# A change to a kernel

A Trainium2 kernel in raw Bass. Each change is traced through the code before it is run; then its result is given, and at the end why.

## The inputs

From the reference program:

~~~python
D_MODEL = 2048
BATCH = 1
SEQ = 256
DEPTH = 2
N_MIXERS = 2
POOL_WINDOWS = (2, 4, 8, 16)
N_POOL_GROUPS = 4
POOL_GROUP_DIM = D_MODEL // N_POOL_GROUPS
ATTN_PATTERNS = ((128, 1), (512, 4), (2048, 16))
N_ATTN_GROUPS = 3
HEAD_DIM = 128
N_SLOTS = 8
GROUP_WIDTH = N_SLOTS * HEAD_DIM
QKV_WIDTH = 3 * N_ATTN_GROUPS * GROUP_WIDTH
BLOCK = 128
N_TOTAL_HEADS = N_ATTN_GROUPS * N_SLOTS
D_FF = 4 * D_MODEL
LN_EPS = 1e-5
DEEPNORM_ALPHA = (2 * DEPTH) ** 0.25
DEEPNORM_BETA = (8 * DEPTH) ** -0.25
N_POOL_LAYERS = (DEPTH + 1) // 2
N_ATTN_LAYERS = DEPTH // 2
DEPTH_2 = 1
MIX_WIDTH = D_MODEL
SSM_WIDTH = MIX_WIDTH // 2
SSM_GROUP = 16
SSM_GROUPS = SSM_WIDTH // SSM_GROUP
SSM_STATE = 64
DT_MIN = 1e-3
DT_MAX = 1e-1
QK_NOPE_DIM = 128
QK_ROPE_DIM = 64
V_HEAD_DIM = 128
MLA_WIDTH = MIX_WIDTH - SSM_WIDTH
MLA_HEADS = MLA_WIDTH // V_HEAD_DIM
Q_LORA_RANK = D_MODEL // 4
KV_LORA_RANK = D_MODEL // 8
ROPE_THETA = 10000.0
Q_BLOCK = 128
CONV_WIDTH = 3
RMS_EPS = 1e-6
def setup_inputs(seed=0):
    out = dict(first_inputs(seed))
    for name, value in second_inputs(seed + 1).items():
        if name != "x":
            out[name + "_2"] = value
    return out
def setup_inputs(seed=0):
    import zlib
    import numpy as np
    out = dict(_drawn_inputs(seed))
    spreads = {}
    factors = {'attn_norm_w_2': 3.322,
     'ssm_lambda_re_2': 200.0,
     'ssm_lambda_im_2': 32.088,
     'ssm_log_dt_2': 35.856,
     'ssm_b_re_2': 44.576,
     'ssm_b_im_2': 45.088,
     'ssm_c_re_2': 44.448,
     'ssm_c_im_2': 44.68,
     'ssm_b_glu_2': 3.357}
    for name, (base, spread) in spreads.items():
        noise = np.random.default_rng([zlib.crc32(name.encode()), seed]).standard_normal(out[name].shape)
        drawn = base * np.exp(spread * noise) if base else spread * noise
        out[name] = __import__('jax').numpy.asarray(drawn.astype(out[name].dtype))
    for name, factor in factors.items():
        out[name] = (out[name] * factor).astype(out[name].dtype)
    return out
~~~

## The kernel

This version passes the check below. Parts that the changes do not touch are left out, as marked.

~~~python
from contextlib import ExitStack
import concourse.bass as bass
from concourse import mybir
F32 = mybir.dt.float32
F32R = mybir.dt.float32r
I32 = mybir.dt.int32
ALU = mybir.AluOpType
ACT = mybir.ActivationFunctionType
AX = mybir.AxisListType
P = 128
T = 256
D = 2048
# ... lines 13 to 18 left out
N_HEADS = 8
N_GROUPS = 3
HD = 128
ROPE = 64
ALPHA = 4.0 ** 0.25
LN_EPS = 1e-5
RMS_EPS = 1e-6
ATTN_SCALE = HD ** -0.5
MLA_SCALE = (HD + ROPE) ** -0.5
POOL_WINDOWS = (2, 4, 8, 16)
PAD = 16
STEP = 4
ROUND = 8
# ... lines 32 to 37 stand in the diff
          ("mlp1", 32), ("mixer", 11), ("ffn", 33))
QUAD, N_QUADS = {}, 0
for _name, _n in STAGES:
    QUAD[_name] = N_QUADS
    N_QUADS += _n
BLOCK, _b = {}, 0
for _name, _n in (("pool_in", 4), ("pool_group", 4), ("mlp0", 16), ("mlp1", 16), ("proj", 4), ("ffn", 22)):
    BLOCK[_name] = _b
    _b += _n
UNITS, _u = {}, 4
# ... lines 48 to 88 left out
NORM = {n: i for i, (n, _) in enumerate(NORMS)}
PIECES = [max(1, t // 4) for _, t in NORMS]
PIECE0 = [sum(PIECES[:i]) for i in range(len(PIECES))]
GELU_LINE = 2.0 * (2.0 / 3.141592653589793) ** 0.5
GELU_CUBE = 0.044715 * GELU_LINE
V_BANKS = (1, 3, 4, 5)
LAST_ORDER = (12, 13, 14, 15, 6, 7, 8, 9, 0, 1, 2, 3, 4, 5, 10, 11)
V_ROW = N_GROUPS * HD
ATTN_WIDTHS = ((4 * V_ROW,) * 4, (CW,) * 4, (CW, CW, 16, 16))
QK_BANK = (2, 3, 0, 1, 2, 3)
# ... lines 99 to 106 stand in the diff
FILL = {c: n for n, c in enumerate([("glu", i) for i in range(4)] + [("out_ssm", i) for i in range(4)]
                                  + [("out_mla", i) for i in range(4)])}
class Steps:
    def __init__(self, eng, sem):
        self.eng, self.sem, self.n, self.it, self.per = eng, sem, 0, None, 0
    def __call__(self, ins):
        ins.then_inc(self.sem, 1)
        self.n += 1
    def settle(self):
        if self.it is None:
# ... lines 117 to 125 left out
def build(nc, x_t, x_rows, gain_rows, weights, ssm_compact, ssm_skip, features, consts, dist_table, ssm_lam, positions, out):
    with ExitStack() as ctx:
# ... lines 128 to 220 left out
        y_mix = at("y_mix", 24, [P, 8, T])
# ... lines 222 to 226 left out
        gelu_tmp = at("gelu_tmp", 65, [P, 8, T])
        gelu_hi = at("gelu_hi", 73, [P, 8, T], F32R)
        gelu_lo = at("gelu_lo", 81, [P, 8, T], F32R)
# ... lines 230 to 239 left out
        ps = ctx.enter_context(nc.psum_tensor("ps", [P, 8, 512], F32))
# ... lines 241 to 290 left out
        drive_done, state_copied, scan_done, scan_rest_done, y_done, y_ready = (
            sem(n) for n in ("drive_done", "state_copied", "scan_done", "scan_rest_done", "y_done", "y_ready"))
        x_tail_free, mla_sq, mla_var, mla_root = sem("x_tail_free"), sem("mla_sq"), sem("mla_var"), sem("mla_root")
        ssm_sq, ssm_var, ssm_root, ssm_high, ssm_low, y_other = (sem(n) for n in ("ssm_sq", "ssm_var", "ssm_root", "ssm_high", "ssm_low", "y_other"))
        gelu_sq, gelu_arg, gelu_sig, gelu_ready, gelu_hi_ready, gelu_lo_ready, glu_sig, gated = (
            sem(n) for n in ("gelu_sq", "gelu_arg", "gelu_sig", "gelu_ready", "gelu_hi_ready", "gelu_lo_ready", "glu_sig", "gated"))
# ... lines 297 to 329 left out
        def scan_steps(eng, step, tmp, first, n, j0, j1):
            pairs = slice(first, first + n)
# ... lines 332 to 334 left out
        def scan_levels(eng, step, tmp, first, n):
            pairs = slice(first, first + n)
# ... lines 337 to 340 left out
        def scan_carry(eng, step, tmp, first, n):
            m, pairs = ROUND - 1, slice(first, first + n)
            sv, shape = scan_view(pairs), [P, n, m, m]
            fa, fb = (tmp[:, i, 0:n * m * m].rearrange("p (s j b) -> p s j b", j=m, b=m) for i in range(2))
            for r, (pa, pb, o) in enumerate(((pow_re, pow_im, ALU.subtract), (pow_im, pow_re, ALU.add))):
# ... lines 346 to 355 left out
        def scan_shift(eng, step, first, n):
            pairs = slice(first, first + n)
# ... lines 358 to 367 left out
        def copy_y(op, hf, n, rest, low=None):
            a, k = n // 4, n % 4
            banks, tiles = (slice(4, 6), slice(0, 4)) if hf == 0 else (slice(6, 7), slice(4, 6)) if (rest if low is None else low) else (slice(7, 8), slice(6, 8))
            src = ps[32 * k:32 * k + 32, banks, :].rearrange("p n (c a x) -> p (n c) a x", c=2, a=4)[:, :, a].rearrange(
                "p c (j b) -> p c j b", j=ROUND)
            dst = y_mix[32 * a:32 * a + 32, tiles, :].rearrange("p c (b j k) -> p c k j b", j=ROUND, k=STEP)[:, :, k]
            return op(dst, src, *rest)
        @block.sync
        def _(sp):
# ... lines 377 to 384 left out
            for p in range(4):
# ... lines 386 to 389 left out
                elif p < 3:
# ... lines 391 to 444 left out
            def load_mixer(i0, i1):
                for kind, i in MIXER[i0:i1]:
# ... lines 447 to 466 left out
            for h in range(2):
                c = slice(1024 * h, 1024 * h + 1024)
                sp.wait_ge(tok_y, 2 * h + 2)
                sp.dma_start(ov[:, 0, c], out_rows[:, 0, c]).then_inc(out_landed, 16)
            for nb in (1, 3):
                c = slice(512 * nb, 512 * nb + 512)
# ... lines 473 to 476 left out
        def _(act):
# ... lines 478 to 485 left out
            def norm_square(name, src, p):
# ... lines 487 to 489 left out
                act.activation(norm_tmp(name)[:, p * w:p * w + w, :], src[:, p * w:p * w + w, :],
                               ACT.Square).then_inc(norm_sq, 1)
# ... lines 492 to 494 left out
            def norm_root(name):
# ... lines 496 to 498 left out
                act.activation(std[:], norm_ps(name), ACT.Sqrt, scale=1.0 / (NORMS[k][1] * P), bias=ccol("rms_eps")).then_inc(norm_std, 1)
# ... lines 500 to 510 left out
            def x_piece(name, y, tt, p):
# ... lines 512 to 516 left out
                for i in range(4):
                    k = 4 * p + i
                    o, turned_x = y[:, p, i, :], ps[:, TURNED_IN[name][tt][p], i * P:i * P + P]
                    if bias is None:
                        ins = act.activation(o, turned_x, ACT.Copy, scale=fcol(gain, g0 + k))
                    else:
                        ins = act.activation(o, turned_x, ACT.Identity, scale=fcol(gain, g0 + k), bias=fcol(bias, b0 + k))
# ... lines 524 to 564 left out
            def table_out(j, last=False):
# ... lines 566 to 570 left out
                for i in range(STEP):
                    rows = slice(32 * i, 32 * i + 32)
# ... lines 573 to 586 left out
            def mlp(name, tables=False):
                q0, b0, h0 = QUAD[name], BLOCK[name], HIDDEN[name]
                n = FF // HID
                def activate(g):
# ... lines 591 to 593 left out
                    act.activation(hid[:], hid[:], ACT.Square).then_inc(hidden_ready, 1)
# ... lines 595 to 631 left out
            for p in range(1, 4):
                x_high(p)
                c = slice(512 * p, 512 * p + 512)
# ... lines 635 to 640 left out
            for p in range(3):
                c = slice(512 * p, 512 * p + 512)
# ... lines 643 to 710 left out
            act.activation(rope_wave[:], rope_wave[:], ACT.Sin, scale=ccol("sign")).then_inc(trig_ready, 1)
# ... lines 712 to 727 left out
            def exps(h):
                act.wait_ge(shift_ready, h + 1)
                act.activation(score[:, :, 0:128], score[:, :, 0:128], ACT.Exp, bias=row_max[:, 0:1], scale=ATTN_SCALE,
                               accum_out=row_den[:, 0:1])
                act.activation(score[:, :, 128:384], score[:, :, 128:384], ACT.Exp, bias=row_max[:, 1:2], scale=ATTN_SCALE,
                               accum_out=row_den[:, 1:2]).then_inc(exp_done, 1)
            def attn_head(h):
# ... lines 735 to 737 left out
                if h:
                    exps(h - 1)
# ... lines 740 to 754 left out
            exps(N_HEADS - 1)
# ... lines 756 to 762 left out
            def row_squares(tt):
                act.wait_ge(rows_biased, 4 * tt + 4)
                act.activation(xn[:, tt, :], resid[:, tt, :], ACT.Square, accum_out=row_square[:, tt:tt + 1]).then_inc(rows_squared, 1)
            def square_root(tt):
                act.wait_ge(rows_squared, tt + 1)
                act.activation(row_std[:, tt:tt + 1], row_square[:, tt:tt + 1], ACT.Sqrt, scale=1.0 / D, bias=ccol("rms_eps")).then_inc(tok_std, 1)
# ... lines 769 to 774 left out
            for nb in range(4):
                act.activation(row_block(xn, 0, nb), row_block(resid, 0, nb), ACT.Copy, scale=row_rstd[:, 0:1]).then_inc(tok_xc, 1)
# ... lines 777 to 789 left out
            def hi_mixer(i0, i1):
                for c in MIXER[i0:i1]:
                    hi_of(*c)
# ... lines 793 to 811 left out
            def y_copies(hf, n0, n1, last):
                act.wait_ge(y_done, hf + 1)
                for n in range(n0, n1):
                    ins = copy_y(act.activation, hf, n, (ACT.Copy,))
                if last:
                    ins.then_inc(y_ready, 1)
            stage("attn2", 0)
            hi_mixer(4, 7)
            stage("attn2", 1)
            hi_mixer(7, 8)
            copy_u(0)
            hi_mixer(8, 10)
            for i in range(4):
                copy_state(i)
            hi_mixer(10, 12)
            copy_u(1)
            hi_mixer(12, 14)
            for i in range(4, 8):
                copy_state(i)
            hi_mixer(14, 16)
            copy_in(2)
            hi_mixer(16, 18)
            act.wait_ge(x_tail_free, 1)
            y_copies(0, 0, 4, False)
# ... lines 836 to 840 left out
            hi_mixer(18, 19)
            y_copies(0, 4, 6, False)
            norm_high("q", cq_hi)
            y_copies(0, 6, 8, False)
            norm_root("kv")
            y_copies(0, 8, 13, False)
            norm_high("kv", ckv_hi)
            y_copies(0, 13, 16, True)
            def copy_q(h):
                act.wait_ge(m_q, h + 1)
                act.activation(m_buf(h, 0, 1), half(0, 0), ACT.Copy).then_inc(m_q_copied, 1)
            def copy_kv(h):
                wait_used(act, *PLACE["mla", h])
                act.activation(m_buf(h, 2, 3), half(1, 0), ACT.Copy).then_inc(m_kv_copied, 1)
# ... lines 855 to 860 left out
            def exps(h):
                act.wait_ge(m_shift, h + 1)
                act.activation(m_prob_buf[:, 0:128], m_prob_buf[:, 0:128], ACT.Exp, bias=m_max[:, 0:1], scale=MLA_SCALE,
                               accum_out=m_den[:, 0:1])
                act.activation(m_prob_buf[:, 128:384], m_prob_buf[:, 128:384], ACT.Exp, bias=m_max[:, 1:2], scale=MLA_SCALE,
                               accum_out=m_den[:, 1:2]).then_inc(m_exp, 1)
            def copy_turned_mla(h):
                act.wait_ge(m_turned, h + 1)
                act.activation(m_turned_buf[:, 0:384], ps[:, 3, 0:384], ACT.Copy).then_inc(m_pt, 1)
            def copy_out(h):
                act.wait_ge(m_out, h + 1)
                act.activation(mla_out[:, h, :], half(4, 0), ACT.Copy).then_inc(m_out_copied, 1)
# ... lines 873 to 879 stand in the diff
            def glu_gate(i):
                n = FILL["glu", i]
                wait_used(act, *PLACE["glu", i])
# ... lines 883 to 893 stand in the diff
                    ins = act.activation(ssm_hi[:, k, :], y_mix[:, k, :], ACT.Copy, scale=fcol("ssm_out_norm_w_2", k))
                ins.then_inc(ssm_high, 1)
            def mla_high(h):
                if h == 0:
                    wait_used(act, *PLACE["glu", 3])
                act.wait_ge(m_out_copied, h + 1)
                act.activation(mla_hi[:, h, :], mla_out[:, h, :], ACT.Copy, scale=fcol("mla_out_norm_w_2", h)).then_inc(norm_hi, 1)
            y_copies(1, 0, 2, False)
            copy_q(0)
            y_copies(1, 2, 4, False)
# ... lines 904 to 951 stand in the diff
            act.activation(ssm_std[:], ps[:, 5, 0:2], ACT.Sqrt, scale=1.0 / (8 * P), bias=ccol("gated_eps")).then_inc(ssm_root, 1)
            for g in range(4, N_HEADS):
                mla_high(g)
            hi_mixer(33, 37)
            act.wait_ge(mla_var, 1)
            act.activation(mla_std[:], ps[:, 5, 2:4], ACT.Sqrt, scale=1.0 / (8 * P), bias=ccol("rms_eps")).then_inc(mla_root, 1)
            hi_mixer(37, 44)
            tail("ffn2", "rms_eps", y_x, QUAD["ffn"])
            q0, b0, h0, n = QUAD["ffn"], BLOCK["ffn"], HIDDEN["ffn"], FF2 // HID
            def conv_first(g, half_):
# ... lines 962 to 964 left out
                for nt in range(4):
                    i = g * 4 + (half_ * (FF2 // P) + nt)
                    ins = act.activation(conv[:, 4 * half_ + nt, :], up_sum[:, half_, nt, :], ACT.Identity,
                                         scale=fcol("ffn_conv_w_2", i + 2 * (2 * FF2 // P)), bias=fcol("ffn_conv_b_2", i))
# ... lines 969 to 999 left out
            for nb in (0, 2):
                o = row_block(out_rows, 1, nb)
                act.activation(o, o, ACT.Copy, scale=row_rstd[:, 1:2]).then_inc(final_scaled, 1)
            for nb in (0, 2):
                act.wait_ge(final_scaled, nb // 2 + 1)
                c = slice(512 * nb, 512 * nb + 512)
                act.dma_start(ov[:, 1, c], out_rows[:, 1, c]).then_inc(out_landed, 16)
        @block.vector
        def _(dve):
            step = Steps(dve, dve_steps)
            def lo1(q, s, width=CW):
                dve.wait_ge(hi_ready, q * SLOTS + (s + 1))
                dve.tensor_tensor(wlo[:, s, 0:width], raw[:, s, 0:width], whi[:, s, 0:width].bitcast(F32),
                                  ALU.subtract).then_inc(lo_ready, 1)
# ... lines 1014 to 1020 left out
            def norm(name, gain, src, dst_hi, dst_lo):
# ... lines 1022 to 1028 left out
                def lo(p):
                    dve.wait_ge(norm_hi, LO0[name] + p + 1)
                    a = slice(p * w, p * w + w)
                    dve.tensor_tensor(dst_lo[:, a, :], y[:, a, :], dst_hi[:, a, :].bitcast(F32), ALU.subtract).then_inc(norm_lo, 1)
# ... lines 1033 to 1043 left out
            def add_half(tt, nb, bank, sem_, value, scale=None):
                r = row_block(resid, tt, nb)
                if scale is None:
                    ins = dve.tensor_tensor(r, r, ps[:, bank, :], ALU.add)
                else:
                    ins = dve.scalar_tensor_tensor(out=r, in0=ps[:, bank, :], scalar=scale[:, tt:tt + 1], in1=r, op0=ALU.mult, op1=ALU.add)
# ... lines 1050 to 1073 left out
            def normalise(name, tt):
                open_rstd(name, tt)
                for nb in range(4):
# ... lines 1077 to 1079 left out
                    else:
                        ins = dve.tensor_scalar(x, x, row_mv[:, tt, 0:1], r, ALU.subtract, ALU.mult)
                    ins.then_inc(tok_xc, 1)
            def x_low(name, y, tt, p):
                dve.wait_ge(norm_hi, LO0[name] + 4 * tt + p + 1)
                o = slice(4 * p, 4 * p + 4), slice(tt * P, tt * P + P)
                dve.tensor_tensor(xlo[:, o[0], o[1]], y[:, p], xhi[:, o[0], o[1]].bitcast(F32), ALU.subtract).then_inc(norm_lo, 1)
            def tail(name, last, sem_, base, y, q, widths=(CW,) * 4, none=False, scale=None):
                rms, n = GAIN[name][2] is None, len(last)
                def add_last(i):
                    nb, banks, place, _ = last[i]
                    wait_used(dve, *place)
                    add_half(1, nb, banks[1], sem_, base + n + i + 1, scale)
                for i, (nb, banks, _, done) in enumerate(last):
                    dve.wait_ge(tail_done, done)
                    add_half(0, nb, banks[0], sem_, base + i + 1, scale)
# ... lines 1096 to 1104 left out
                elif n == 2:
# ... lines 1106 to 1160 left out
            def mlp(name):
                q0, h0 = QUAD[name], HIDDEN[name]
                n = FF // HID
                def split(g, hi=hid_hi, lo=hid_lo):
                    dve.wait_ge(hidden_hi, g + (h0 + 1))
                    dve.tensor_tensor(lo[:], hid[:], hi[:].bitcast(F32), ALU.subtract).then_inc(hidden_lo, 1)
# ... lines 1167 to 1186 left out
            def reduce_angle(out_, angle, tmp, turns, quarter, right):
# ... lines 1188 to 1197 left out
                ts(tmp, tmp, magic, None, ALU.subtract)
# ... lines 1199 to 1203 left out
            def x_low_first(p):
                a = slice(4 * p, 4 * p + 4)
                dve.wait_ge(x_hi_ready, p + 1)
                dve.tensor_tensor(xlo[:, a, :], x_in[:, a, :], xhi[:, a, :].bitcast(F32), ALU.subtract).then_inc(x_lo_ready, 1)
            x_low_first(0)
            for s in range(SLOTS):
                dve.wait_ge(piece_hi, s + 1)
                dve.tensor_tensor(wlo[:, s, 0:512], raw[:, s, 0:512], whi[:, s, 0:512].bitcast(F32), ALU.subtract).then_inc(piece_lo, 1)
            lr, li, dt = lam[:, 0, :], lam[:, 1, :], par[:, 0, :]
            for p in range(1, 4):
                x_low_first(p)
                c = slice(512 * p, 512 * p + 512)
                for s in range(SLOTS):
# ... lines 1217 to 1220 left out
                    dve.tensor_tensor(wlo[:, s, c], raw[:, s, c], whi[:, s, c].bitcast(F32),
                                      ALU.subtract).then_inc(piece_lo if p < 3 else lo_ready, 1)
            for p in range(3):
                c = slice(512 * p, 512 * p + 512)
                dve.wait_ge(piece_hi, 12 + p + 1)
                dve.tensor_tensor(wlo[:, :, c], raw[:, :, c], whi[:, :, c].bitcast(F32), ALU.subtract)
            for s in range(SLOTS):
                dve.wait_ge(hi_ready, SLOTS + s + 1)
                dve.tensor_tensor(wlo[:, s, 1536:CW], raw[:, s, 1536:CW], whi[:, s, 1536:CW].bitcast(F32), ALU.subtract).then_inc(lo_ready, 1)
# ... lines 1230 to 1242 left out
            def parameters():
# ... lines 1244 to 1246 left out
                step(dve.tensor_scalar(n_re, a_re, 1.0, None, ALU.subtract))
# ... lines 1248 to 1256 left out
                op(z_im, z_im, tmp, ALU.subtract)
# ... lines 1258 to 1276 left out
            def pooled_mean(g):
                dve.wait_ge(summed, g + 1)
                res = (win_a if (4 - g) % 2 else win_b)[:, :, PAD:PAD + T]
                dve.scalar_tensor_tensor(out=res, in0=res, scalar=1.0 / POOL_WINDOWS[3 - g], in1=u_pad[:, g, :, PAD:PAD + T],
                                         op0=ALU.mult, op1=ALU.subtract).then_inc(pooled, 1)
            def pooled_low(g):
                dve.wait_ge(pooled_hi, g + 1)
                res = win_a if (4 - g) % 2 else win_b
                dve.tensor_tensor(pool_lo[g % 3][:], res[:, :, PAD:PAD + T], pool_hi[g % 3][:].bitcast(F32),
                                  ALU.subtract).then_inc(pooled_lo, 1)
# ... lines 1287 to 1294 left out
            def mixed_low(g):
                grp = 3 - g
                dve.wait_ge(y_hi, g + 1)
                dve.tensor_tensor(xlo[:, 4 * grp:4 * grp + 4, :], u_pad[:, g, :, PAD:PAD + T],
                                  xhi[:, 4 * grp:4 * grp + 4, :].bitcast(F32), ALU.subtract).then_inc(y_lo, 1)
# ... lines 1300 to 1334 left out
            for nb in range(3):
# ... lines 1336 to 1340 left out
                elif nb == 1:
# ... lines 1342 to 1376 left out
            def head_low(h):
                dve.wait_ge(head_hi, h + 1)
                dve.tensor_tensor(heads_lo[:, bass.ds(h, 1), :].rearrange("p a t -> p (a t)"), half(7, 0),
                                  heads_hi[:, bass.ds(h, 1), :].rearrange("p a t -> p (a t)").bitcast(F32), ALU.subtract).then_inc(head_lo, 1)
# ... lines 1381 to 1426 left out
            def gain_block(tt, nb):
                r = row_block(resid, tt, nb)
                step(dve.scalar_tensor_tensor(out=r, in0=r, scalar=row_mv[:, tt, 0:1], in1=row["mlp1_g"][:, 512 * nb:512 * nb + 512],
                                              op0=ALU.subtract, op1=ALU.mult))
# ... lines 1431 to 1478 left out
            def lo_mixer(i0, i1):
                for c in MIXER[i0:i1]:
                    lo1(*PLACE[c], MIXER_WIDTH[c[0]] if c[0] in MIXER_WIDTH else CW)
# ... lines 1482 to 1495 left out
            def rope_head(h):
                dve.wait_ge(m_q, h + 1)
                dve.tensor_tensor(m_buf(h, 1, 2), half(5 if h else 2, 0), rope_wave[:], ALU.mult).then_inc(rope_ready, 1)
            def softmax_in(h):
                dve.wait_ge(m_score, h + 1)
                step(dve.tensor_tensor(m_prob_buf[:, 0:384], ps[:, 2, 0:384], ccol("causal"), ALU.add))
                step.settle()
                step(dve.tensor_reduce(m_max[:, 0:1], m_prob_buf[:, 0:128], AX.X, ALU.max))
                step(dve.tensor_reduce(m_max[:, 1:2], m_prob_buf[:, 128:384], AX.X, ALU.max))
                step.settle()
                dve.tensor_scalar(m_max[:], m_max[:], -MLA_SCALE, None, ALU.mult).then_inc(m_shift, 1)
            def softmax_out(h):
                dve.wait_ge(m_exp, h + 1)
                step(dve.reciprocal(m_den[:], m_den[:]))
                step.settle()
                dve.tensor_scalar(m_prob_buf[:, 0:128], m_prob_buf[:, 0:128], m_den[:, 0:1], None, ALU.mult)
                dve.tensor_scalar(m_prob_buf[:, 128:384], m_prob_buf[:, 128:384], m_den[:, 1:2], None, ALU.mult).then_inc(m_prob, 1)
# ... lines 1513 to 1530 stand in the diff
                dve.sem_inc(fill_free, 1)
                dve.scalar_tensor_tensor(out=y_mix[:, a, :], in0=gate_out[:, a, :], scalar=1.0, in1=y_mix[:, a, :],
                                         op0=ALU.add, op1=ALU.mult).then_inc(gated, 1)
            def gated_low(i):
                dve.wait_ge(ssm_high, i + 1)
                for k in range(2 * i, 2 * i + 2):
                    ins = dve.scalar_tensor_tensor(out=ssm_lo[:, k, :], in0=y_mix[:, k, :], scalar=fcol("ssm_out_norm_w_2", k),
                                                   in1=ssm_hi[:, k, :].bitcast(F32), op0=ALU.mult, op1=ALU.subtract)
                ins.then_inc(ssm_low, 1)
# ... lines 1540 to 1543 left out
            def add_ssm(nb):
                wait_used(dve, *PLACE["out_ssm", 2 * nb + 1])
                for tt in range(2):
                    r = row_block(resid, tt, nb)
                    ins = dve.scalar_tensor_tensor(out=r, in0=ps[:, fill_bank("out_ssm", nb) + tt, :], scalar=ssm_rstd[:, tt:tt + 1], in1=r,
                                                   op0=ALU.mult, op1=ALU.add)
                ins.then_inc(fill_free, 1)
            def mla_low(h):
                dve.wait_ge(norm_hi, LO0["mla"] + h + 1)
                dve.scalar_tensor_tensor(out=mla_lo[:, h, :], in0=mla_out[:, h, :], scalar=fcol("mla_out_norm_w_2", h),
                                         in1=mla_hi[:, h, :].bitcast(F32), op0=ALU.mult, op1=ALU.subtract).then_inc(norm_lo, 1)
            lo_mixer(4, 8)
            lo_mixer(8, 10)
# ... lines 1557 to 1559 left out
            lo_mixer(10, 11)
            steps_of(0, 4, 7)
            lo_mixer(11, 12)
            steps_of(0, 7, 8)
            scan_levels(dve, step, scan_tmp, 0, SCAN_DVE)
            lo_mixer(12, 13)
            close_scan(0)
            lo_mixer(13, 14)
            dve.wait_ge(state_copied, 7)
            steps_of(1, 1, 3)
            lo_mixer(14, 15)
            steps_of(1, 3, 6)
            lo_mixer(15, 16)
            steps_of(1, 6, 8)
            lo_mixer(16, 17)
            scan_levels(dve, step, scan_tmp, 16, SCAN_DVE)
            close_scan(1)
            wave_k()
            norm("q", "mla_q_norm_w_2", mix_in[:, 0:4, :], cq_hi, cq_lo)
            lo_mixer(17, 18)
            norm("kv", "mla_kv_norm_w_2", mix_in[:, 4:6, :], ckv_hi, ckv_lo)
            rope_k()
            dve.wait_ge(y_done, 2)
            for n in range(8):
# ... lines 1584 to 1617 stand in the diff
                mla_low(g)
            ssm_scale()
            add_ssm(0)
            lo_mixer(33, 34)
            for g in range(4, N_HEADS):
                mla_low(g)
            add_ssm(1)
            lo_mixer(34, 36)
            for nb in range(2, 4):
                lo_mixer(32 + 2 * nb, 34 + 2 * nb)
# ... lines 1628 to 1631 left out
            for nb in range(2):
                lo_mixer(40 + 2 * nb, 42 + 2 * nb)
# ... lines 1634 to 1645 left out
            tail("ffn2", last, fill_free, FILL["out_mla", 2], y_x, QUAD["ffn"], scale=mla_rstd)
# ... lines 1647 to 1662 left out
            def group(g, q, q_up, adds, last=False):
# ... lines 1664 to 1678 left out
                def split(hi, lo):
                    dve.wait_ge(hidden_hi, g + (h0 + 1))
                    dve.tensor_tensor(lo[:], hid[:], hi[:].bitcast(F32), ALU.subtract).then_inc(hidden_lo, 1)
# ... lines 1682 to 1732 left out
        def _(pool):
# ... lines 1734 to 1765 left out
            with pool.Fori(0, JOBS) as j:
# ... lines 1767 to 1769 left out
                for e in range(2):
                    tile = bass.ds(j * 2 + e, 1)
                    def product(first, table, n, both, wide):
# ... lines 1773 to 1780 left out
                        for g in range(2):
                            rows = slice(64 * g, 64 * g + 64)
# ... lines 1783 to 1814 left out
                step(pool.tensor_scalar(hop[:, n, 2, :], hop[:, n, 1, :], -1.0, None, ALU.mult))
                step.settle()
            pool.sem_inc(powers_ready, 1)
            rest = 16 - SCAN_DVE
            for hf in range(2):
                first = 16 * hf + SCAN_DVE
                pool.wait_ge(state_copied, 4 * hf + 4)
                scan_steps(pool, step, rest_tmp, first, rest, 1, ROUND)
                scan_levels(pool, step, rest_tmp, first, rest)
                for s0 in range(0, rest, 2):
# ... lines 1825 to 1830 stand in the diff
                step(pool.tensor_tensor(ssm_tmp[:, a, :], y_mix[:, a, :], y_mix[:, a, :], ALU.mult))
                step.settle()
                if i:
                    step(pool.tensor_tensor(ssm_tmp[:, 0:2, :], ssm_tmp[:, 0:2, :], ssm_tmp[:, a, :], ALU.add))
                    step.settle()
            pool.tensor_tensor(ssm_tmp[:, 0, :], ssm_tmp[:, 0, :], ssm_tmp[:, 1, :], ALU.add).then_inc(ssm_sq, 1)
            for h in range(N_HEADS):
                o = mla_out[:, h, :]
                pool.wait_ge(m_out_copied, h + 1)
                step(pool.tensor_tensor(mla_square[:] if h else mla_sum[:], o, o, ALU.mult))
# ... lines 1841 to 1848 left out
        def _(pe):
# ... lines 1850 to 1859 left out
            def tile(o, s, off, stride, kts, xh, xl, x_ready=None):
                for k in range(kts):
                    if x_ready is not None and k % 4 == 0:
                        pe.wait_ge(x_ready[0], x_ready[1] + k // 4 + 1)
                    c = slice(off + k * stride, off + k * stride + P)
                    ins = three(o, whi[:, s, c], wlo[:, s, c], xh[:, k, :], xl[:, k, :], k == 0, k == kts - 1)
                return ins
            def wide_high(q, s, o, ks):
                for k in ks:
                    c = slice(k * P, k * P + P)
                    ins = pe.matmul(o, whi[:, s, c], x_pair[:, k].rearrange("p h t -> p (h t)"), start=k == 0, stop=False)
                return ins
            def wide_low(q, s, o, ks):
                for k in ks:
                    c = slice(k * P, k * P + P)
# ... lines 1875 to 1888 left out
            def rows_first(name, q, width, between):
                for tt in range(2):
                    o, t = ps[:, ROWED_IN[name] + tt, 0:width], slice(tt * P, tt * P + P)
                    for p in range(4):
# ... lines 1893 to 1906 left out
                        elif p == 2:
# ... lines 1908 to 1915 left out
            def rows_mixed(name, q, width, between):
                def place(tt):
                    return ps[:, ROWED_IN[name] + tt, 0:width], slice(tt * P, tt * P + P)
# ... lines 1919 to 1959 left out
            def quad_tile(q, set_, s, slot, n_used, x_ready=None, order=range(DT), free=False):
                chunk(q, slot)
                o = block_ps(set_)[:, s, :]
                for n, k in enumerate(order):
                    if x_ready is not None and n % 4 == 0:
                        pe.wait_ge(x_ready[0], x_ready[1] + n // 4 + 1)
                    c = slice(k * P, k * P + P)
# ... lines 1967 to 1984 left out
            def rows_tile(o, s, tt, kts, xh, xl, first, last, j0=0):
                t = slice(tt * P, tt * P + P)
                for j, k in enumerate(kts, j0):
                    c = slice(j * 512, j * 512 + 512)
# ... lines 1989 to 1992 left out
            def turn_x(name, src, tt):
                for nb in range(4):
                    pe.wait_ge(tok_xc, 8 * TURNED[name] + 4 * tt + nb + 1)
                    for i in range(4):
                        c = slice(512 * nb + i * P, 512 * nb + i * P + P)
# ... lines 1998 to 2065 left out
            for p in range(4):
                for s in range(SLOTS):
# ... lines 2068 to 2088 left out
                    elif s == SLOTS - 1:
# ... lines 2090 to 2126 left out
            def v_part(h, j):
# ... lines 2128 to 2131 left out
                for tt in range(2):
                    o, t = ps[:, tt, 0:V_ROW], slice(tt * P, tt * P + P)
                    for k in range(4 * j, 4 * j + 4):
                        c = slice((k - 4 * j) * V_ROW, (k - 4 * j + 1) * V_ROW)
# ... lines 2136 to 2139 left out
            def qk(h, n):
                if n in (2, 3):
                    pe.wait_ge(v_ready, h + 1)
                elif 6 * h + n > 1:
# ... lines 2144 to 2215 left out
            for tt in range(2):
                for s in range(SLOTS):
# ... lines 2218 to 2226 left out
                    elif s % 2:
# ... lines 2228 to 2290 left out
            def project_q(h):
                q, s = PLACE["mla", h]
                chunk(q, s)
                if h:
                    pe.wait_ge(m_q_copied, h)
                if h >= 2:
                    pe.wait_ge(rope_ready, h + 1)
                for j in range(2):
                    ins = tile(half((0, 5 if h else 2)[j], 0), s, j * P, 256, 4, cq_hi, cq_lo)
                ins.then_inc(m_q, 1)
            def project_k(h):
                q, s = PLACE["mla", h]
                tile(half(1, 0), s, 1024, P, 2, ckv_hi, ckv_lo).then_inc(chunk_used, 1)
            def project_v():
# ... lines 2305 to 2307 left out
                for i in range(4):
                    nb, tt = i // 2, i % 2
                    if i == 2:
                        pe.wait_ge(y_ready, 1)
                    o, t = ps[:, V_BANKS[i], :], slice(tt * P, tt * P + P)
                    for k in range(2):
                        c = slice(1024 * k + 512 * nb, 1024 * k + 512 * nb + 512)
# ... lines 2315 to 2318 left out
            def mla_scores(h):
                pe.wait_ge(m_q_copied, h + 1)
                pe.wait_ge(m_kv_copied, h + 1)
                pe.wait_ge(rope_ready, h + 2)
                q, waved_q, k = m_buf(h, 0, 1), m_buf(h, 1, 2), m_buf(h, 2, 3)
                for qt in range(2):
                    o = ps[:, 2, 128 * qt:128 + 256 * qt]
                    t, keys = slice(qt * P, qt * P + P), slice(0, P + P * qt)
                    pe.matmul(o, q[:, t], k[:, keys], start=True, stop=False)
                    ins = pe.matmul(o, waved_q[:, t], k_rope[:, keys], start=False, stop=True)
                ins.then_inc(m_score, 1)
            def mla_turn(h):
                pe.wait_ge(m_prob, h + 1)
                for b in range(3):
                    ins = pe.transpose(ps[:, 3, b * P:(b + 1) * P], m_prob_buf[:, b * P:(b + 1) * P], ccol("ident"))
                ins.then_inc(m_turned, 1)
            def mla_mix(h):
                pe.wait_ge(m_pt, h + 1)
                pt, c = m_turned_buf, slice(h % 4 * HD, h % 4 * HD + HD)
                v = [v_all[2 * (h // 4) + tt][:, c] for tt in range(2)]
                pe.matmul(ps[:, 4, 0:128], v[0], pt[:, 0:128], start=True, stop=True)
                pe.matmul(ps[:, 4, 128:256], v[0], pt[:, 128:256], start=True, stop=False)
                pe.matmul(ps[:, 4, 128:256], v[1], pt[:, 256:384], start=False, stop=True).then_inc(m_out, 1)
            def fill_glu(i, j):
                n = FILL["glu", i]
                q, s = PLACE["glu", i]
                if j == 0:
                    if i == 0:
                        pe.wait_ge(y_ready, 2)
                        pe.wait_ge(y_other, 1)
                    if n >= 2:
                        pe.wait_ge(fill_free, n - 1)
                    chunk(q, s)
                ins = tile(half(6 + n % 2, j), s, j * P, 256, 8, gelu_hi, gelu_lo, (gelu_lo_ready, 0) if i + j == 0 else None)
                if j:
                    ins.then_inc(chunk_used, 1)
            def out_rows_tile(kind, i, tt):
                hi, lo = (ssm_hi, ssm_lo) if kind == "out_ssm" else (mla_hi, mla_lo)
                k0 = 4 * (i % 2)
                return rows_tile(ps[:, fill_bank(kind, i // 2) + tt, :], PLACE[kind, i][1], tt, range(k0, k0 + 4), hi, lo, i % 2 == 0, i % 2 == 1)
            def out_ready(kind, i):
# ... lines 2360 to 2364 left out
                        pe.wait_ge(m_kv_copied, N_HEADS)
                elif i % 2 == 0 and n != 6:
                    pe.wait_ge(fill_free, 4 if n == 4 else 5 if n == 7 else n - 1)
                if i < 2 and kind == "out_ssm":
                    pe.wait_ge(ssm_low, 2 * i + 2)
                elif i < 2:
                    pe.wait_ge(norm_lo, LO0["mla"] + 4 * i + 4)
            def out_fill(kind, i, tt):
                if tt == 0:
                    out_ready(kind, i)
# ... lines 2375 to 2385 stand in the diff
                for tt in range(2):
                    ins = pe.matmul(ps[:, 5, tt:tt + 1], ssm_tmp[:, 0, tt * P:tt * P + P], ones[:, 0:1], start=True, stop=True)
                ins.then_inc(ssm_var, 1)
            def mla_squares():
                pe.wait_ge(ssm_root, 1)
                pe.wait_ge(mla_sq, 1)
                for tt in range(2):
                    ins = pe.matmul(ps[:, 5, 2 + tt:3 + tt], mla_sum[:, tt * P:tt * P + P], ones[:, 0:1], start=True, stop=True)
                ins.then_inc(mla_var, 1)
            pe.wait_ge(norm_lo, LO0["q"] + 1)
            project_q(0)
            pe.wait_ge(norm_lo, LO0["kv"] + 1)
            project_v()
            pe.wait_ge(v_copied, 1)
# ... lines 2400 to 2426 stand in the diff
            out_fill("out_ssm", 3, 1)
            mla_squares()
            for i in range(4, 8):
                for tt in range(2):
                    out_fill("out_ssm", i, tt)
            for i in range(4):
                for tt in range(2):
                    out_fill("out_mla", i, tt)
            for tt in range(2):
                for i in range(4, 8):
# ... lines 2437 to 2443 left out
                    elif i % 2:
# ... lines 2445 to 2491 left out
def pack_weights(i):
# ... lines 2493 to 2535 left out
    chunks = {"proj": np.concatenate([rows(w[:, 0:512]), columns(w[:, 512:1792]), columns(np.concatenate([w[:, 1792:1856], w[:, 1824:1856], w[:, 1792:1824]], axis=1))]), "mla": mla,
              "glu": columns(i["ssm_w_glu_2"][0], 8), "out_ssm": blocks(w_out[0:1024]), "out_mla": blocks(w_out[1024:2048]),
              "v": ukv[:, :, :, 1].transpose(1, 0, 2, 3).reshape(1, P, CW)}
    parts += [np.stack([chunks[kind][n] for kind, n in MIXER]), ffn(i["ffn_w_up_2"][0], i["ffn_w_down_2"][0])]
    return np.concatenate(parts)
def pack_ssm(i):
    import numpy as np
    compact, skip = np.zeros((P, PAIRS, 4, 16), np.float32), np.zeros((PAIRS, STEP, 32, STEP, 32), np.float32)
    for n, part in enumerate(("re", "im")):
        b, c = i[f"ssm_b_{part}_2"][0].reshape(PAIRS, P, 16), i[f"ssm_c_{part}_2"][0].transpose(0, 2, 1).reshape(PAIRS, P, 16)
# ... lines 2546 to 2582 left out
~~~

## The check

Each version is built for the chip and then run in the instruction-level simulator with its race detector on. The run must end, and the outputs must be finite and agree with the reference within bounds. A version can fail by a data race, a semaphore race, a deadlock, NaN or inf, wrong values, a read of memory that it has not written, or a refusal by the build. The simulator fills memory that was never written with NaN and refuses most reads of bytes that still belong to an earlier tile.

## Change 1, to the kernel above

~~~diff
--- before.py
+++ after.py
@@ -32,6 +32,7 @@
 PAIRS = 32
 JOBS = 16
 SCAN_DVE = 12
+Y_ACT = 11
 WARM = 20
 TWO_PI = 6.283185307179586
 STAGES = (("pool_in", 4), ("pool_group", 1), ("pool_out", 4), ("mlp0", 32), ("attn", 24), ("attn_out", 2),
@@ -99,8 +100,8 @@
 MIXER = [("proj", i) for i in range(15)] + [("v", 0)]
 for _i in range(8):
     MIXER.append(("mla", _i))
-    if 3 <= _i <= 6:
-        MIXER.append(("glu", _i - 3))
+    if 4 <= _i <= 7:
+        MIXER.append(("glu", _i - 4))
 MIXER += [("out_ssm", i) for i in range(8)] + [("out_mla", i) for i in range(8)]
 PLACE = {c: (QUAD["mixer"] + i // SLOTS, i % SLOTS) for i, c in enumerate(MIXER)}
 MIXER_WIDTH = {"mla": 1280}
@@ -873,7 +874,7 @@
             def gelu(hf):
                 act.wait_ge(gelu_arg, hf + 1)
                 t = gelu_tmp[:, 4 * hf:4 * hf + 4, :]
-                act.activation(t, t, ACT.Tanh, scale=0.5).then_inc(gelu_sig, 1)
+                act.activation(t, t, ACT.Tanh, scale=0.5 * GELU_CUBE).then_inc(gelu_sig, 1)
             def gelu_high(hf):
                 act.wait_ge(gelu_ready, hf + 1)
                 act.activation(gelu_hi[:, 4 * hf:4 * hf + 4, :], y_mix[:, 4 * hf:4 * hf + 4, :], ACT.Copy).then_inc(gelu_hi_ready, 1)
@@ -883,11 +884,9 @@
                 for j in range(2):
                     ins = act.activation(gate_out[:, 2 * i + j, :], half(6 + n % 2, j), ACT.Tanh, scale=0.25, bias=fcol("ssm_b_glu_2", 2 * i + j))
                 ins.then_inc(glu_sig, 1)
-            def gelu_square(hf):
-                act.wait_ge(y_ready, 1 + hf)
-                if hf:
-                    act.wait_ge(y_other, 1)
-                act.activation(gelu_tmp[:, 4 * hf:4 * hf + 4, :], y_mix[:, 4 * hf:4 * hf + 4, :], ACT.Square, scale=GELU_CUBE ** 0.5).then_inc(gelu_sq, 1)
+            def gelu_square():
+                act.wait_ge(y_ready, 1)
+                act.activation(gelu_tmp[:, 0:4, :], y_mix[:, 0:4, :], ACT.Square).then_inc(gelu_sq, 1)
             def gated_high(i):
                 act.wait_ge(gated, i + 1)
                 for k in range(2 * i, 2 * i + 2):
@@ -904,48 +903,58 @@
             copy_v_all(0)
             y_copies(1, 4, 6, False)
             copy_v_all(1)
-            gelu_square(0)
+            gelu_square()
             copy_v_all(2)
             y_copies(1, 6, 7, False)
             copy_v_all(3)
             copy_kv(0)
             hi_mixer(19, 20)
+            gelu(0)
             copy_q(1)
-            y_copies(1, 7, 16, True)
+            y_copies(1, 7, Y_ACT, True)
             exps(0)
             copy_kv(1)
-            gelu(0)
+            copy_q(2)
             copy_turned_mla(0)
-            copy_q(2)
-            gelu_square(1)
             copy_out(0)
-            gelu(1)
             exps(1)
             copy_kv(2)
-            gelu_high(0)
+            hi_mixer(20, 21)
             copy_q(3)
             copy_turned_mla(1)
+            gelu(1)
+            gelu_high(0)
+            copy_out(1)
+            exps(2)
+            copy_kv(3)
+            hi_mixer(21, 22)
+            copy_q(4)
+            copy_turned_mla(2)
             gelu_high(1)
-            hi_mixer(20, 21)
-            copy_out(1)
-            hi_mixer(21, 22)
-            for h in range(2, N_HEADS):
-                exps(h)
-                if h < N_HEADS - 1:
-                    copy_kv(h + 1)
-                if 3 <= h <= 6:
-                    glu_gate(h - 3)
+            copy_out(2)
+            exps(3)
+            hi_mixer(22, 23)
+            copy_kv(4)
+            copy_q(5)
+            hi_mixer(23, 24)
+            for h in range(3, N_HEADS - 1):
                 copy_turned_mla(h)
+                glu_gate(h - 3)
+                copy_out(h)
+                exps(h + 1)
                 if h < N_HEADS - 2:
-                    copy_q(h + 2)
-                if h < N_HEADS - 1:
-                    hi_mixer(2 * h + 18, 2 * h + 19)
-                copy_out(h)
-                if h < N_HEADS - 1:
-                    hi_mixer(2 * h + 19, 2 * h + 20)
-                if 3 <= h <= 6:
+                    copy_kv(h + 2)
+                if h == N_HEADS - 2:
                     gated_high(h - 3)
+                hi_mixer(2 * h + 18, 2 * h + 19)
+                if h < N_HEADS - 3:
+                    copy_q(h + 3)
+                hi_mixer(2 * h + 19, 2 * h + 20)
+                if h < N_HEADS - 2:
+                    gated_high(h - 3)
+            copy_turned_mla(N_HEADS - 1)
             hi_mixer(32, 33)
+            copy_out(N_HEADS - 1)
             for g in range(4):
                 mla_high(g)
             act.wait_ge(ssm_var, 1)
@@ -1513,18 +1522,13 @@
             def gelu_in(hf):
                 t = gelu_tmp[:, 4 * hf:4 * hf + 4, :]
                 dve.wait_ge(gelu_sq, hf + 1)
-                dve.scalar_tensor_tensor(out=t, in0=t, scalar=GELU_LINE, in1=y_mix[:, 4 * hf:4 * hf + 4, :],
+                dve.scalar_tensor_tensor(out=t, in0=t, scalar=GELU_LINE / GELU_CUBE, in1=y_mix[:, 4 * hf:4 * hf + 4, :],
                                          op0=ALU.add, op1=ALU.mult).then_inc(gelu_arg, 1)
             def gelu_out(hf):
                 u = y_mix[:, 4 * hf:4 * hf + 4, :]
                 dve.wait_ge(gelu_sig, hf + 1)
                 dve.scalar_tensor_tensor(out=u, in0=gelu_tmp[:, 4 * hf:4 * hf + 4, :], scalar=1.0, in1=u,
                                          op0=ALU.add, op1=ALU.mult).then_inc(gelu_ready, 1)
-            def gelu_low(hf):
-                u = y_mix[:, 4 * hf:4 * hf + 4, :]
-                dve.wait_ge(gelu_hi_ready, hf + 1)
-                dve.tensor_tensor(gelu_lo[:, 4 * hf:4 * hf + 4, :], u, gelu_hi[:, 4 * hf:4 * hf + 4, :].bitcast(F32),
-                                  ALU.subtract).then_inc(gelu_lo_ready, 1)
             def gate_y(i):
                 a = slice(2 * i, 2 * i + 2)
                 dve.wait_ge(glu_sig, i + 1)
@@ -1584,34 +1588,43 @@
                 copy_y(dve.tensor_copy, 1, n, ())
             rope_head(0)
             for n in range(8, 16):
-                ins = copy_y(dve.tensor_copy, 1, n, ())
-            ins.then_inc(y_other, 1)
+                copy_y(dve.tensor_copy, 1, n, ())
             lo_mixer(18, 19)
             gelu_in(0)
+            for n in range(Y_ACT, 16):
+                ins = copy_y(dve.tensor_copy, 1, n, (), True)
+            ins.then_inc(y_other, 1)
             rope_head(1)
             softmax_in(0)
-            lo_mixer(19, 20)
             softmax_out(0)
             rope_head(2)
+            lo_mixer(19, 20)
+            softmax_in(1)
             gelu_out(0)
+            softmax_out(1)
             gelu_in(1)
-            softmax_in(1)
+            rope_head(3)
+            lo_mixer(20, 21)
+            softmax_in(2)
             gelu_out(1)
-            softmax_out(1)
-            rope_head(3)
-            gelu_low(0)
-            lo_mixer(20, 22)
-            gelu_low(1)
-            for h in range(2, N_HEADS):
-                softmax_in(h)
+            softmax_out(2)
+            rope_head(4)
+            lo_mixer(21, 22)
+            softmax_in(3)
+            lo_mixer(22, 23)
+            softmax_out(3)
+            rope_head(5)
+            lo_mixer(23, 24)
+            for h in range(3, N_HEADS - 1):
+                gate_y(h - 3)
+                softmax_in(h + 1)
+                if h == N_HEADS - 2:
+                    gated_low(h - 3)
+                softmax_out(h + 1)
+                if h < N_HEADS - 3:
+                    rope_head(h + 3)
+                lo_mixer(2 * h + 18, 2 * h + 20)
                 if h < N_HEADS - 2:
-                    rope_head(h + 2)
-                softmax_out(h)
-                if 3 <= h <= 6:
-                    gate_y(h - 3)
-                if h < N_HEADS - 1:
-                    lo_mixer(2 * h + 18, 2 * h + 20)
-                if 3 <= h <= 6:
                     gated_low(h - 3)
             lo_mixer(32, 33)
             for g in range(4):
@@ -1825,6 +1838,13 @@
                     scan_carry(pool, step, rest_tmp, first + s0, 2)
                 scan_shift(pool, step, first, rest)
                 pool.sem_inc(scan_rest_done, 1)
+            pool.wait_ge(y_ready, 2)
+            pool.wait_ge(y_other, 1)
+            pool.tensor_tensor(gelu_tmp[:, 4:8, :], y_mix[:, 4:8, :], y_mix[:, 4:8, :], ALU.mult).then_inc(gelu_sq, 1)
+            for hf in range(2):
+                a = slice(4 * hf, 4 * hf + 4)
+                pool.wait_ge(gelu_hi_ready, hf + 1)
+                pool.tensor_tensor(gelu_lo[:, a, :], y_mix[:, a, :], gelu_hi[:, a, :].bitcast(F32), ALU.subtract).then_inc(gelu_lo_ready, 1)
             for i in range(4):
                 a = slice(2 * i, 2 * i + 2)
                 pool.wait_ge(gated, i + 1)
@@ -2375,11 +2395,6 @@
                 ins = out_rows_tile(kind, i, tt)
                 if tt:
                     ins.then_inc(chunk_used, 1)
-            def fill(h, part):
-                if 2 <= h <= 5:
-                    fill_glu(h - 2, part)
-                elif h >= 6:
-                    out_fill("out_ssm", h - 6, part)
             def ssm_squares():
                 pe.wait_ge(ssm_sq, 1)
                 pe.wait_ge(rope_ready, N_HEADS + 1)
@@ -2400,27 +2415,27 @@
             project_k(0)
             pe.wait_ge(v_copied, 4)
             project_q(1)
-            for h in range(N_HEADS):
-                mla_scores(h)
-                if h < N_HEADS - 1:
-                    project_k(h + 1)
+            mla_scores(0)
+            project_k(1)
+            project_q(2)
+            for h in range(N_HEADS - 1):
+                mla_turn(h)
+                mla_scores(h + 1)
+                mla_mix(h)
                 if h < N_HEADS - 2:
-                    project_q(h + 2)
-                    mla_turn(h)
-                    fill(h, 0)
-                    mla_mix(h)
-                    fill(h, 1)
-                elif h == N_HEADS - 2:
-                    fill(h, 0)
-                    mla_turn(h)
-                    fill(h, 1)
-                    mla_mix(h)
-                else:
-                    fill(h, 0)
-                    fill(h, 1)
-                    mla_turn(h)
-                    out_fill("out_ssm", 2, 0)
-                    mla_mix(h)
+                    project_k(h + 2)
+                if h < N_HEADS - 3:
+                    project_q(h + 3)
+                if 2 <= h <= 5:
+                    fill_glu(h - 2, 0)
+                    fill_glu(h - 2, 1)
+            out_fill("out_ssm", 0, 0)
+            out_fill("out_ssm", 0, 1)
+            mla_turn(N_HEADS - 1)
+            out_fill("out_ssm", 1, 0)
+            mla_mix(N_HEADS - 1)
+            out_fill("out_ssm", 1, 1)
+            out_fill("out_ssm", 2, 0)
             ssm_squares()
             out_fill("out_ssm", 2, 1)
             out_fill("out_ssm", 3, 0)
~~~

### Trace

1. Hunks, in order.
- `Y_ACT = 11` is a new constant.
- The `MIXER` loop moves the glu chunks from beside mla 3..6 to beside mla 4..7.
- ACT `gelu` scale becomes `0.5 * GELU_CUBE`.
- `gelu_square()` covers half 0 only, with no scale, on `gelu_tmp`, `y_mix` and `gelu_sq`.
- The ACT schedule is rewritten. ACT copies y half 1 for n 0..10, `copy_q` runs three heads ahead, and glu gates sit in a loop over h = 3..6.
- DVE `gelu_in` takes `GELU_LINE / GELU_CUBE`, and `gelu_low` goes.
- The DVE schedule is rewritten. DVE copies n 11..15 with `low=True` (bank 6), then increments `y_other`.
- Pool gains the half-1 square (`gelu_sq`) and both gelu_lo subtractions (`gelu_lo_ready`).
- PE drops `fill` and reorders to turn(h), scores(h+1), mix(h), project_k(h+2), project_q(h+3), glu.

2. Gelu arithmetic. The buffer holds y², then (y² + LINE/CUBE)·y, then tanh(0.5·CUBE·that), which is tanh(0.5(LINE·y + CUBE·y³)). The old form gave the same value, so the scale moved cleanly.

3. Can Pool's increment of `gelu_sq` meet DVE's wait for 1? Pool first passes `pool.wait_ge(y_ready, 2)`. ACT raises that on its last `y_copies(1, 7, Y_ACT, True)` copy, after `gelu_square()` in its strict FIFO queue. DVE also raises `y_other` only after `gelu_in(0)` has passed its own wait. The second increment cannot stand in for the first.

4. Pool operands: `y_mix`, `gelu_tmp`, `gelu_hi` and `gelu_lo` all come from `at(...)`, while PSUM is `ps`. No Pool operand is in PSUM. `gelu_lo` is written after `gelu_hi_ready`, which follows `gelu_ready`. Its reader `fill_glu(0, 0)` waits on `gelu_lo_ready` 1 and 2. What else shares those addresses is left out.

5. Coverage of y half 1. ACT writes n 0..10 for tiles 4:6, DVE writes n 11..15 for tiles 4:6, and DVE writes all of tiles 6:8. With `low=True` the bank is slice(6,7), so every piece is written once.
Are the readers kept apart in bank 6? ACT's n = 7..10 touch quadrants 3,0,1,2 of bank 6. DVE's n = 11..15 touch 3,0,1,2,3. DVE begins them after `gelu_in(0)`. ACT begins its own after `gelu(0)`, which waits only for that same `gelu_arg`, and `copy_q(1)`. No wait separates the two streams. The Trainium skill's PSUM page counts two engines reading one bank × quadrant at once as a collision. This is possible, depending on timing and on whether reads against reads are flagged. The destination bytes are disjoint.

6. Buffer reuse under the new PE order. turn(h+1) overwrites bank 3 after mix(h) waited `m_pt` h+1. scores(h+1) overwrites bank 2 after turn(h) waited `m_prob` h+1. mix(1) needs `m_pt` 2, and ACT's `copy_turned_mla(1)` follows `copy_out(0)`, so bank 4 is drained. softmax_in(1) rewrites `m_prob_buf` after `m_score` 2, which PE raises after turn(0). These hold.

7. Chunk numbering. proj takes 0..14, v 15, mla0..mla4 16..20, glu0 21, mla5 22, glu1 23, mla6 24, glu2 25, mla7 26, glu3 27. PE's uses run k0, k1, k2, k3, k4, glu0, k5, glu1, k6, glu2, k7, glu3. That is the same order, so `chunk_used` counts line up.

8. First trips, asking for each `project_q(h)` whether its low half is made before DVE blocks on `rope_head(h)`.
- Head 2 uses chunk 18: `lo_mixer(18, 19)` is before `rope_head(2)`.
- Head 3 uses chunk 19: `lo_mixer(19, 20)` is before `rope_head(3)`.
- Head 4 uses chunk 20: `lo_mixer(20, 21)` is before `rope_head(4)`.
- Head 5 uses chunk 22: `lo_mixer(22, 23)` is before `rope_head(5)`.
ACT's `hi_mixer(22, 23)` also precedes `copy_q(5)`, and it needs only k2 if slots number four. The straight-line part advances.

9. First loop trip on DVE, h = 3: `gate_y(0)`, `softmax_in(4)`, `softmax_out(4)`, then `if h < N_HEADS - 3: rope_head(h + 3)`. Since 3 < 5, this is `rope_head(6)`, and `lo_mixer(2 * h + 18, 2 * h + 20)` = `lo_mixer(24, 26)` comes after it. The last low half made before is chunk 23.
`rope_head(6)` opens with `dve.wait_ge(m_q, h + 1)`, that is m_q ≥ 7. Only `project_q(6)` raises m_q to 7. PE issues it in its own trip h = 3, and it begins with `chunk(q, s)` for `PLACE["mla", 6]`, chunk 24, then multiplies `wlo[:, s, c]` of that slot.
Chunk 24's low half is produced by `lo1`, through DVE's `lo_mixer(24, 26)`, queued behind the blocked wait. DVE waits for PE and PE waits for DVE.

10. Could something else make chunk 24's low half? The mixer's printed `lo_mixer` calls cover every index from 4 on in sequence on DVE, and a second producer would double the count. The body of `chunk` is left out. Its role before `tile`, which reads `wlo`, requires the `lo_ready` count. Were it not to wait, PE would race with `lo1` instead.
ACT does not break the ring. It runs `hi_mixer(24, 25)` and then stops in `copy_q(6)` on the same `m_q` 7.

11. Comparison with the old order: rope_head(6) stood in trip h = 4, mla6 was chunk 25, and `lo_mixer(24, 26)` had run in trip h = 3. The new lookahead of three heads took the rope one trip earlier without moving the low split. Trip h = 4 has the same shape: `rope_head(7)` before `lo_mixer(26, 28)`, with mla7 at 26.

12. Remaining places. Trips 5 and 6 have no rope_head. The tail `out_fill` order is ssm 0, 1, 2, in chunk order, with the squares between the two parts of ssm 2. Nothing there changes the result.

13. Weighing. The ring DVE `rope_head(6)` → PE `project_q(6)` → DVE `lo_mixer(24, 26)` closes on every schedule. The shared read of bank 6 comes earlier in time but is only possible, and it rests on overlap. The forecast is a hang in the MLA loop, with a reported bank conflict as the lesser alternative.

Verdict before the run: it deadlocks (chance of passing: 4 in 100).

### Result

The version failed with a data race.

~~~text
PsumBankConflict: PSUM bank conflict (core 0): DVE READ(ps) and the earlier Activation READ(ps) both use PSUM bank 6, partitions 64-95, and nothing orders them: the earlier instruction is Activation instruction #1024 and engine DVE is only synchronized with Activation instructions through #1022.
Prior Instruction I-2150 : ACT Activation wait:S[y_done]>=2 out=[dt.float32@y_mix_114_set+66562:[[2048, 32], [256, 2], [4, 8], [32, 8]]] in=[dt.float32@ps_set+265280:[[4096, 32], [256, 2], [1, 64]], 0, 1, 0] func=ActivationFunctionType.Copy 
Current Instruction I-4424 : DVE TensorCopy out=[dt.float32@y_mix_114_set+197634:[[2048, 32], [256, 2], [4, 8], [32, 8]]] in=[dt.float32@ps_set+265408:[[4096, 32], [256, 2], [1, 64]]] 
~~~

## Trying a fix

Step 5 found the two streams: Activation #1024 (n = 6), which it did not list, and the DVE copy n = 14 read bank 6, partitions 64-95; DVE is ordered only through #1022. DVE must wait for y_ready 2, covering n = 6 to 10. Step 9's ring also needs chunks 24 and 26 split before their ropes.

~~~diff
--- before.py
+++ after.py
@@ -1592,4 +1592,5 @@
             lo_mixer(18, 19)
             gelu_in(0)
+            dve.wait_ge(y_ready, 2)
             for n in range(Y_ACT, 16):
                 ins = copy_y(dve.tensor_copy, 1, n, (), True)
@@ -1622,7 +1623,8 @@
                     gated_low(h - 3)
                 softmax_out(h + 1)
+                lo_mixer(2 * h + 18, 2 * h + 19)
                 if h < N_HEADS - 3:
                     rope_head(h + 3)
-                lo_mixer(2 * h + 18, 2 * h + 20)
+                lo_mixer(2 * h + 19, 2 * h + 20)
                 if h < N_HEADS - 2:
                     gated_low(h - 3)
~~~

ACT needs only gelu_in(0) and project_q(1) before y_ready 2, and both precede the new DVE wait, so it should open. Chunk 24 then precedes rope_head(6) and chunk 26 precedes rope_head(7), in the order of ACT's high halves and with unchanged counts. Left-out buffer sharing, above all around Pool's gelu work, and left-out waits in out_ready remain the main risk; a pass is more likely than not. Chance of passing: 77 in 100.

The patched version passed the check.

The run confirms that both edits together pass; the patched version was not run on a chip. The wait cures the conflict but gives up all overlap of the two engines on bank 6, even across quadrants. The wait was not tested without the split, so the hang is unproven by a run. The forecast's "ACT needs only gelu_in(0) and project_q(1)" is incomplete: `copy_kv(0)` also waits for `project_k(0)`. PE issues that before `project_q(1)`, so the new wait still opens.

## Why change 1 failed

The deciding rule is in the message and in the Trainium skill's PSUM page: overlapping ACT and DVE reads of one bank × quadrant raise an error and mostly return wrong data, so a chip is harmed whenever the two overlap. Before the change, ACT alone copied from bank 6, and DVE's half-1 copies used bank 7.

For the ring, the rule is that an engine must not wait for a product whose inputs it makes later in its own queue. Before the change, the split of chunks 24 and 25 in trip h = 3 preceded `rope_head(6)` in trip h = 4.

The trace in hindsight. Step 5 found the right two streams but called the collision "possible, depending on timing", which step 13 repeats as "only possible", and left open "whether reads against reads are flagged". The PSUM page it cites counts ScalarE-read with VectorE-read as a collision, and the check asks whether anything orders the accesses, not whether they overlap in time. With no wait between them, this fault was as certain as the ring and earlier in the program.

Step 5 also looked only at ACT's n = 7..10. It passed over `y_copies(1, 6, 7, False)`, which stands after `gelu_square()` and is the reported partner.

Step 13 then ranked the hang first because it "closes on every schedule". The ring of step 9 agrees with the printed code, with the left-out `chunk` likely waiting for the low half. The patched version no longer has it, because `lo_mixer(2 * h + 18, 2 * h + 19)` now comes before `rope_head(h + 3)`.

To carry over. When a change gives a second engine part of a PSUM bank's copies, list both engines' accesses by bank and quadrant and name the wait that orders each pair in the same bank and quadrant, reads against reads included. Such a pair left unordered is a certain failure of this check and outranks a hang further down the program.
